# Re-timed S5 and retention side work, and a finer split of the final down-projection, norm and output tail

A Trainium2 kernel in raw Bass, reviewed for correctness before it was run.

## The reference

~~~python
import math
import jax, jax.numpy as jnp
from jax import lax
import numpy as np
D_MODEL = 2048
BATCH = 1
SEQ = 256
DEPTH = 1
CHUNK = 64
RET_WIDTH = D_MODEL // 2
RET_HEADS = 8
RET_HEAD_DIM = RET_WIDTH // RET_HEADS
SSM_WIDTH = D_MODEL - RET_WIDTH
SSM_GROUP = 16
SSM_GROUPS = SSM_WIDTH // SSM_GROUP
SSM_STATE = 64
D_FF = -(-8 * D_MODEL // (3 * 256)) * 256
IN_WIDTH = 4 * RET_WIDTH + SSM_WIDTH
ROPE_BASE = 10000.0
EPS = 1e-6
kernel_name = "hybrid_retention_s5_block"
def rmsnorm(x, g):
    xf = x.astype(jnp.float32)
    y = xf * lax.rsqrt(jnp.mean(xf * xf, axis=-1, keepdims=True) + EPS) * g.astype(jnp.float32)
    return y.astype(x.dtype)
def rope(x, pos):
    dh = x.shape[-1]
    half = dh // 2
    freqs = ROPE_BASE ** (-jnp.arange(half, dtype=jnp.float32) / half)
    ang = pos[:, None] * freqs[None, :]
    cos = jnp.cos(ang)[None, :, None, :]
    sin = jnp.sin(ang)[None, :, None, :]
    xf = x.astype(jnp.float32)
    x1, x2 = xf[..., :half], xf[..., half:]
    return jnp.concatenate([x1 * cos - x2 * sin, x2 * cos + x1 * sin], axis=-1)
def retention_group(q, k, v, g, gn_gain):
    b, s, h, dk = q.shape
    n_chunks = s // CHUNK
    hh = jnp.arange(h, dtype=jnp.float32)
    log_g = jnp.log1p(-(2.0 ** (-5.0 - hh)))
    q = q.reshape(b, n_chunks, CHUNK, h, dk)
    k = k.reshape(b, n_chunks, CHUNK, h, dk) * (dk ** -0.5)
    v = v.astype(jnp.float32).reshape(b, n_chunks, CHUNK, h, dk)
    idx = jnp.arange(CHUNK, dtype=jnp.float32)
    dist = jnp.abs(idx[:, None] - idx[None, :])
    intra_decay = jnp.exp(log_g[:, None, None] * dist)
    scores = jnp.einsum('bnqhd,bnkhd->bnhqk', q, k) * intra_decay
    intra = jnp.einsum('bnhqk,bnkhe->bnqhe', scores, v)
    k_dec = jnp.exp(log_g[None, :] * (CHUNK - 1 - idx)[:, None])
    kv = jnp.einsum('bnchd,bnche->nbhde', k * k_dec[..., None], v)
    chunk_dec = jnp.exp(log_g * CHUNK)[:, None, None]
    def step(state, kv_i):
        return state * chunk_dec + kv_i, state
    _, state_prev = lax.scan(step, jnp.zeros_like(kv[0]), kv)
    q_dec = jnp.exp(log_g[None, :] * (idx + 1.0)[:, None])
    inter = jnp.einsum('bnchd,nbhde->bnche', q * q_dec[..., None], state_prev)
    out = (intra + inter).reshape(b, s, h, dk)
    mu = jnp.mean(out, axis=-1, keepdims=True)
    var = jnp.mean(jnp.square(out - mu), axis=-1, keepdims=True)
    out = ((out - mu) * lax.rsqrt(var + EPS)).reshape(b, s, h * dk) * gn_gain.astype(jnp.float32)
    return jax.nn.silu(g.astype(jnp.float32)) * out
def s5_group(u, a_re, a_im, log_dt, b_re, b_im, c_re, c_im, d_skip, w_glu, b_glu, out_gain):
    b, s, _ = u.shape
    f32 = jnp.float32
    uf = u.astype(f32).reshape(b, s, SSM_GROUPS, SSM_GROUP)
    lam = lax.complex(a_re.astype(f32), a_im.astype(f32))
    dt = jnp.exp(log_dt.astype(f32))[:, None]
    lam_bar = jnp.exp(lam * dt)
    b_c = lax.complex(b_re.astype(f32), b_im.astype(f32))
    b_bar = ((lam_bar - 1.0) / lam)[..., None] * b_c
    bu = lax.complex(jnp.einsum('gpc,bsgc->bsgp', jnp.real(b_bar), uf),
                     jnp.einsum('gpc,bsgc->bsgp', jnp.imag(b_bar), uf))
    a = jnp.broadcast_to(lam_bar, bu.shape)
    def combine(left, right):
        a_l, b_l = left
        a_r, b_r = right
        return a_r * a_l, a_r * b_l + b_r
    _, states = lax.associative_scan(combine, (a, bu), axis=1)
    y = (jnp.einsum('gcp,bsgp->bsgc', c_re.astype(f32), jnp.real(states))
         - jnp.einsum('gcp,bsgp->bsgc', c_im.astype(f32), jnp.imag(states)))
    y = (y + d_skip.astype(f32).reshape(SSM_GROUPS, SSM_GROUP) * uf).reshape(b, s, SSM_WIDTH)
    y1 = jax.nn.gelu(y)
    y = y1 * jax.nn.sigmoid(y1 @ w_glu.astype(f32) + b_glu.astype(f32))
    return rmsnorm(y, out_gain)
def setup_inputs(seed: int = 0) -> dict:
    key = jax.random.key(seed)
    ks = jax.random.split(key, 24)
    f32 = jnp.float32
    L = DEPTH
    def nrm(k, shape, scale):
        return jax.random.normal(k, shape, f32) * scale
    def gain(k, shape):
        return 1.0 + 0.02 * jax.random.normal(k, shape, f32)
    n = jnp.arange(SSM_STATE, dtype=f32)
    return {
        "x": nrm(ks[0], (BATCH, SEQ, D_MODEL), 1.0),
        "norm_mix_g": gain(ks[1], (L, D_MODEL)),
        "w_in": nrm(ks[2], (L, D_MODEL, IN_WIDTH), D_MODEL ** -0.5),
        "ret_gn_g": gain(ks[3], (L, RET_WIDTH)),
        "ssm_a_re": -0.5 + 0.01 * nrm(ks[4], (L, SSM_GROUPS, SSM_STATE), 1.0),
        "ssm_a_im": math.pi * n + 0.01 * nrm(ks[5], (L, SSM_GROUPS, SSM_STATE), 1.0),
        "ssm_log_dt": jax.random.uniform(ks[6], (L, SSM_GROUPS), f32, math.log(1e-3), math.log(1e-1)),
        "ssm_b_re": nrm(ks[7], (L, SSM_GROUPS, SSM_STATE, SSM_GROUP), (2 * SSM_GROUP) ** -0.5),
        "ssm_b_im": nrm(ks[8], (L, SSM_GROUPS, SSM_STATE, SSM_GROUP), (2 * SSM_GROUP) ** -0.5),
        "ssm_c_re": nrm(ks[9], (L, SSM_GROUPS, SSM_GROUP, SSM_STATE), (2 * SSM_STATE) ** -0.5),
        "ssm_c_im": nrm(ks[10], (L, SSM_GROUPS, SSM_GROUP, SSM_STATE), (2 * SSM_STATE) ** -0.5),
        "ssm_d": nrm(ks[11], (L, SSM_WIDTH), 1.0),
        "ssm_w_glu": nrm(ks[12], (L, SSM_WIDTH, SSM_WIDTH), SSM_WIDTH ** -0.5),
        "ssm_b_glu": nrm(ks[13], (L, SSM_WIDTH), 0.01),
        "ssm_out_g": gain(ks[14], (L, SSM_WIDTH)),
        "w_out": nrm(ks[15], (L, D_MODEL, D_MODEL), D_MODEL ** -0.5),
        "norm_ffn_g": gain(ks[16], (L, D_MODEL)),
        "w_gate": nrm(ks[17], (L, D_MODEL, D_FF), D_MODEL ** -0.5),
        "w_up": nrm(ks[18], (L, D_MODEL, D_FF), D_MODEL ** -0.5),
        "w_down": nrm(ks[19], (L, D_FF, D_MODEL), D_FF ** -0.5),
        "norm_final_g": gain(ks[20], (D_MODEL,)),
    }
def reference(x, norm_mix_g, w_in, ret_gn_g, ssm_a_re, ssm_a_im, ssm_log_dt, ssm_b_re, ssm_b_im,
              ssm_c_re, ssm_c_im, ssm_d, ssm_w_glu, ssm_b_glu, ssm_out_g, w_out, norm_ffn_g,
              w_gate, w_up, w_down, norm_final_g):
    b, s, _ = x.shape
    pos = jnp.arange(s, dtype=jnp.float32)
    R = RET_WIDTH
    for l in range(DEPTH):
        h = rmsnorm(x, norm_mix_g[l])
        proj = h @ w_in[l]
        q = rope(proj[..., 0:R].reshape(b, s, RET_HEADS, RET_HEAD_DIM), pos)
        k = rope(proj[..., R:2 * R].reshape(b, s, RET_HEADS, RET_HEAD_DIM), pos)
        v = proj[..., 2 * R:3 * R].reshape(b, s, RET_HEADS, RET_HEAD_DIM)
        g = proj[..., 3 * R:4 * R]
        u = proj[..., 4 * R:]
        y_ret = retention_group(q, k, v, g, ret_gn_g[l])
        y_ssm = s5_group(u, ssm_a_re[l], ssm_a_im[l], ssm_log_dt[l], ssm_b_re[l], ssm_b_im[l],
                         ssm_c_re[l], ssm_c_im[l], ssm_d[l], ssm_w_glu[l], ssm_b_glu[l], ssm_out_g[l])
        mix = jnp.concatenate([y_ret, y_ssm.astype(jnp.float32)], axis=-1).astype(x.dtype)
        x = x + mix @ w_out[l]
        h = rmsnorm(x, norm_ffn_g[l])
        x = x + (jax.nn.silu(h @ w_gate[l]) * (h @ w_up[l])) @ w_down[l]
    return rmsnorm(x, norm_final_g)
_drawn_inputs = setup_inputs
def setup_inputs(seed=0):
    import zlib
    import numpy as np
    out = dict(_drawn_inputs(seed))
    spreads = {}
    factors = {'norm_mix_g': 2.801,
     'ret_gn_g': 54.652,
     'ssm_a_re': 200.0,
     'ssm_b_glu': 45.616,
     'ssm_out_g': 100.96,
     'norm_ffn_g': 18.974,
     'norm_final_g': 23.685,
     'ssm_a_im': 44.008,
     'ssm_log_dt': 45.848,
     'ssm_b_re': 61.48,
     'ssm_b_im': 60.192,
     'ssm_c_re': 60.696,
     'ssm_c_im': 61.384}
    for name, (base, spread) in spreads.items():
        noise = np.random.default_rng([zlib.crc32(name.encode()), seed]).standard_normal(out[name].shape)
        drawn = base * np.exp(spread * noise) if base else spread * noise
        out[name] = __import__('jax').numpy.asarray(drawn.astype(out[name].dtype))
    for name, factor in factors.items():
        out[name] = (out[name] * factor).astype(out[name].dtype)
    return out
~~~

## The kernel before

This version passed the check below.

Parts that the change does not touch are left out, as marked.

~~~python
from contextlib import ExitStack
import numpy as np
import concourse.bass as bass
from concourse import mybir
P = 128
D_MODEL = 2048
SEQ = 256
TOK = SEQ // P
CHUNK = 64
HEADS = 8
HEAD_DIM = 128
RET_W = D_MODEL // 2
GROUPS, STATE, CH = 64, 64, 16
D_FF = -(-8 * D_MODEL // (3 * 256)) * 256
IN_W = 5 * RET_W
KB = D_MODEL // P
NCOL = 512
EPS = 1e-6
LOC, NCH = 8, 32
KH = NCH // TOK
SEEN = SEQ + P
KPAD = 2 * LOC - 1
RAW = 4
SPL = 4
CK = 2 * NCOL
GRP = KB // 2
IN_COLS = [8, 9, 4, 5, 0, 2, 1, 3, 6, 7]
N_IN = len(IN_COLS) * GRP
N_GLU = 8
N_OUT = 16
# ... lines 31 to 34 left out
FG = D_FF // NCOL
LOOP0 = FFN0 + 2 * GRP
TURN = 3 * GRP
# ... lines 38 to 40 left out
ALU = mybir.AluOpType
ACT = mybir.ActivationFunctionType
V_MIX, V_FFN, V_BGLU, V_OUTG, V_RETG, V_SGN, V_TURN, V_COUNT = 0, 16, 32, 40, 48, 56, 58, 59
N_VEC = V_COUNT + 32
VEC_COLS = 128
PAR_COL = VEC_COLS + 2 * SEQ
X_IN = VEC_COLS + 3 * GROUPS + KB * SEQ
BG = 8
NB = GROUPS // BG
HALF = GROUPS // 2
HB = NB // 2
CBUF, TBUF = 3, 2
CL_SLOT = (0, 1, 3, 2, 0, 1, 2, 0)
CL_PRIOR = (None, None, None, None, 0, 1, 3, 4)
PARAM_AT = 9
U_TR = (12, 19)
WB_AT = (13, 15, 18, 20, 22, 24, 26, 28)
TR_AT = (15, 17, 21, 23, 25, 27, 29, 31)
V_AT = (21, 23, 25, 27, 29, 31, 33, 35)
LAST_V_AT = V_AT[-1] + 2
ANGLE_AT = (23, 27)
TURN_AT = (26, 31)
DECAYS_AT = (30, 36)
FACTOR_AT = 29
SCAN_AT = (32, 40)
BACK_AT = (35, 45)
CL_AT = (30, 36, 38, 42, 47, 50, 55, 60)
K_AT = (33, 38, 40, 44, 49, 52, 57, 62)
Y_AT = (43, 47, 49, 53, 57, 65, 67, 71)
K_BANK = (4, 5, 6, 6, 6, 6, 6, 6)
Y_BANK = (7, 7, 7, 7, 7, 6, 6, 6)
QK_AT = tuple(GRP * (gi + 1) + 3 for gi in (4, 5, 6, 7))
QK_TR = (45, 53, 65, 69)
SCORE_AT = (58, 58, 61, 62, 72, 72, 75, 76)
DECAY_AT = (62, 62, 65, 66, 76, 76, 79, 80)
DECAY_LOAD = (55, 55, 65, 66, 70, 71, 80, 81)
HEAD_AT = (61, 62, 65, 66, 75, 76, 78, 79)
STATS_AT = (67, 71, 81, 83)
NORM_AT = (81, 85)
RET_TR = (83, 85)
SG_DUE = 4 + GRP - 1 + 8 * GRP + 5
Y1T_MM = (70, 72, 74, 76)
Y1T_OUT = (74, 76, 78, 80)
Y1T_AT = (79, 84)
GLU_ORDER = ((0, 0), (1, 0), (0, 1), (1, 1), (2, 0), (2, 1), (3, 0), (3, 1))
GLU_END = (3, 4, 6, 8)
SIDE_FIRST = (GLU0 + 3, GLU0 + 4)
SIDE_FIRST_LOW = (GLU0 + 4,)
WARM = 4
SQUARES_AT = 8
LAST_ORDER = ((0, 0), (0, 1), (1, 0), (1, 1), (2, 0), (3, 0), (2, 1), (3, 1))
LAST_BANK = {2: 6, 3: 0}
OUT_PARTS = ((0, slice(0, 1024)), (0, slice(1024, 2048)),
             (1, slice(0, 512)), (1, slice(512, 1024)), (1, slice(1024, 1536)))
def build(nc, A, out):
    ctx = ExitStack()
    def sb(name, shape, dt=F32):
        return ctx.enter_context(nc.sbuf_tensor(name, shape, dt))
    def overlay(*layers):
        made, size = {}, 0
        for layer in layers:
            with ExitStack() as scope:
                for name, shape, dt in layer:
                    made[name] = scope.enter_context(nc.sbuf_tensor(name, shape, dt))
                size = max(size, sum(4 * int(np.prod(s[1:])) for _, s, _ in layer))
        sb("room_" + layers[0][0][0], [P, size // 4])
        return made
    def sem(name):
        return ctx.enter_context(nc.semaphore(name))
    with ctx:
        raw = sb("raw", [P, RAW, CK])
        w_hi = sb("w_hi", [P, SPL, CK], F32R)
        w_lo = sb("w_lo", [P, SPL, CK], F32R)
        actA_hi = sb("actA_hi", [P, 8, SEQ], F32R)
        actA_lo = sb("actA_lo", [P, 8, SEQ], F32R)
        m = overlay(
            [("actB_hi", [P, 8, SEQ], F32R), ("actB_lo", [P, 8, SEQ], F32R)],
            [("ffT_hi", [P, 4, SEQ], F32R), ("ffT_lo", [P, 4, SEQ], F32R), ("ff_act", [P, TOK, NCOL], F32)],
        )
        actB_hi, actB_lo, ffT_hi, ffT_lo, ff_act = (m[k] for k in ("actB_hi", "actB_lo", "ffT_hi", "ffT_lo", "ff_act"))
        m = overlay([("x2", [P, TOK, D_MODEL], F32)],
                    [("state", [P, GROUPS, NCH], F32), ("swapped", [P, GROUPS, NCH], F32)],
                    [("below_kT", [P, GROUPS, NCH], F32), ("kT", [P, HEADS, SEQ], F32)],
                    [("warm", [P, NCOL], F32)])
        x2, state, swapped, kT, warm = (m[k] for k in ("x2", "state", "swapped", "kT", "warm"))
        m = overlay([("qT", [P, HEADS, SEQ], F32)], [("u_tok", [P, TOK, 1024], F32)],
                    [("cosA", [P, HALF, NCH], F32), ("sinA", [P, HALF, NCH], F32)])
        qT, u_tok, cosA, sinA = m["qT"], m["u_tok"], m["cosA"], m["sinA"]
        ret = qT
        m = overlay([("u_loc", [P, GROUPS, NCH], F32)],
                    [("ffE_hi", [P, 4, SEQ], F32R), ("ffE_lo", [P, 4, SEQ], F32R)])
        u_loc, ffE_hi, ffE_lo = (m[k] for k in ("u_loc", "ffE_hi", "ffE_lo"))
        m = overlay(
            [("v", [P, TOK, RET_W], F32), ("sg", [P, TOK, RET_W], F32)],
            [("below_uT", [P, TOK, RET_W], F32), ("uT", [P, 8, SEQ], F32)],
            [("below_cosB", [P, TOK, RET_W], F32), ("cosB", [P, HALF, NCH], F32), ("sinB", [P, HALF, NCH], F32)],
            [("below_y1", [P, TOK, RET_W], F32), ("y1", [P, 2, LOC, HB, 2, CH], F32)],
            [("x_tok", [P, TOK, D_MODEL], F32)],
            [("g_final", [P, D_MODEL], F32)],
        )
        v, sg, uT, x_tok, g_final = (m[k] for k in ("v", "sg", "uT", "x_tok", "g_final"))
# ... lines 142 to 196 left out
        ps = ctx.enter_context(nc.psum_tensor("ps", [P, 8, NCOL], F32))
        R_MIX, R_SSM, R_FFN, R_FIN = range(4)
        u_dram = nc.dram_tensor("u_scratch", (RET_W, SEQ), F32, kind="Internal").ap()
        k_dram = nc.dram_tensor("k_scratch", (NB, 2, P, KPAD * CH), F32, kind="Internal").ap()
# ... lines 201 to 221 left out
        S = {n: sem(n) for n in names}
# ... lines 223 to 267 left out
        def _(sp):
            def load(n, src, turn=None):
# ... lines 270 to 274 left out
                glu = turn is None and GLU0 <= n < RET0
                sp.dma_start((raw4 if glu else raw2)[:, slot], src).then_inc(d_raw[slot], 16)
            def load_decay(h):
                if h < 2:
# ... lines 279 to 282 left out
            def before(n):
# ... lines 284 to 305 left out
                if n == GLU0 + 9:
                    sp.wait_ge(S["y1T_mm"], 4)
                    sp.wait_ge(S["score_mm"], HEADS)
                    sp.dma_start(x2[:], A["x_tok"]).then_inc(d_xres, 16)
            for n in range(LOOP0):
                before(n)
# ... lines 312 to 330 left out
            for i, (t, at) in enumerate(OUT_PARTS):
                sp.wait_ge(S["fin_ready"], i + 1)
                sp.dma_start(out[:, t, at], x_gain[:, t, at]).then_inc(d_out, 16)
            sp.wait_ge(d_out, 16 * (len(OUT_PARTS) + 1))
        @block.scalar
        def _(act):
# ... lines 337 to 381 left out
            def side(n):
                gi, r = divmod(n - 4 - (GRP - 1), GRP)
                if n in (11, 12):
# ... lines 385 to 388 left out
                    nc.scalar.activation(ps[:, 4:8], x_tok[:, t].rearrange("p (a b) -> p a b", a=4), ACT.Square,
                                         accum_out=ss[:, R_MIX, t:t + 1]).then_inc(S["ss_ready"], 1)
                if n == 24:
                    act.wait_ge(d_c, 16)
# ... lines 393 to 402 left out
                if 0 <= evac < len(IN_COLS):
                    gi = evac
                    c = IN_COLS[gi]
                    if gi == 0:
                        act.wait_ge(S["rstd_mix_ready"], 1)
                    act.wait_ge(S["pe_done"], GRP * (gi + 1))
                    for t in range(TOK):
                        src = ps[:, 2 * (gi % 2) + t]
# ... lines 411 to 418 left out
                        else:
# ... lines 420 to 422 left out
                            if t == 0 and gi > 4:
                                act.wait_ge(S["qr_ready"], gi - 4)
                        if gi == 8 and t == 0:
                            act.wait_ge(S["y1T_mm"], 4)
# ... lines 427 to 529 left out
            def glu_half(q):
                act.wait_ge(S["zT_ready"], q + 1)
                nc.scalar.activation(sqT[:, 4 * q:4 * q + 4], zT[:, 4 * q:4 * q + 4], ACT.Square
                                     ).then_inc(S["sqT_ready"], 1)
                for c in range(4):
# ... lines 535 to 551 left out
            def x2_square(c):
                act.wait_ge(S["cols_added"], 5 + c)
                for t in range(TOK):
                    if c or t:
                        act.wait_ge(S["x2_sq"], 2 * c + t)
                    nc.scalar.activation(sqT[:, 0:2].rearrange("p a s -> p (a s)"),
                                         x2[:, t, NCOL * c:NCOL * (c + 1)], ACT.Square,
                                         accum_out=ss4[:, 0, c, t:t + 1]).then_inc(S["x2_sq"], 1)
            for n in range(FFN0 + GRP + 4):
                if n < KB // 2:
# ... lines 562 to 568 left out
            def silu(chunks):
                act.wait_ge(S["pe_done"], chunks)
                for t in range(TOK):
                    nc.scalar.activation(ff_act[:, t], ps[:, t], ACT.Silu, scale=rstd[:, R_FFN, t:t + 1]
                                         ).then_inc(S["silu_ready"], 1)
            def ffT_high(count):
                act.wait_ge(S["ffT_mm"], count)
                nc.scalar.activation(ffT_hi[:].rearrange("p (a b) s -> p a (b s)", a=2), ps[:, 4:6], ACT.Copy
                                     ).then_inc(S["ffT_hi_ready"], 1)
            act.wait_ge(S["rstd_ffn_ready"], 1)
            silu(FFN0 + GRP)
            for n in range(FFN0 + GRP + 4, LOOP0 + SPL):
                high(n)
            def turn(j, last=False):
                for c in range(SPL, TURN + SPL):
                    high(None, turn=j, at=LOOP0 + c)
                    if c == GRP + SPL - 1:
                        ffT_high(j + 1)
                        silu(j * TURN + (LOOP0 + GRP))
                    if last and c == 2 * GRP + 8:
                        act.wait_ge(S["ffT_mm"], FG)
                        nc.scalar.activation(ffE_hi[:].rearrange("p (a b) s -> p a (b s)", a=2), ps[:, 0:2], ACT.Copy
                                             ).then_inc(S["ffT_hi_ready"], 1)
            with act.Fori(0, FG - 2) as j:
                turn(j)
            turn(FG - 2, last=True)
            for c in range(SPL, GRP):
                high(TAIL0 + c)
            for i, (c, t) in enumerate(LAST_ORDER):
                act.wait_ge(S["last_added"], i + 1)
                if i:
                    act.wait_ge(S["fin_sq"], i)
                nc.scalar.activation(y1T[:, 0:2].rearrange("p a s -> p (a s)"),
                                     x2[:, t, NCOL * c:NCOL * (c + 1)], ACT.Square,
                                     accum_out=ss4[:, 1, c, t:t + 1]).then_inc(S["fin_sq"], 1)
            act.wait_ge(S["gain_done"], 6)
            act.wait_ge(S["rstd_fin_ready"], 2)
            at = slice(NCOL * 3, NCOL * 4)
            nc.scalar.activation(x_gain[:, 1, at], x_gain[:, 1, at], ACT.Copy, scale=rstd[:, R_FIN, 1:2]
                                 ).then_inc(S["fin1_ready"], 1)
            act.wait_ge(S["fin1_ready"], 1)
            act.dma_start(out[:, 1, at], x_gain[:, 1, at]).then_inc(d_out, 16)
        @block.vector
        def _(dve):
            steps = [0]
            def link(ins):
                steps[0] += 1
                ins.then_inc(S["dve_step"], 1)
                dve.wait_ge(S["dve_step"], steps[0])
            tt, ts, stt = nc.vector.tensor_tensor, nc.vector.tensor_scalar, nc.vector.scalar_tensor_tensor
            def low(n, turn=None, at=None):
                if turn is None:
                    dve.wait_ge(S["high_done"], n + 1)
                    s = n
                else:
                    s = at
                    dve.wait_ge(S["high_done"], turn * TURN + (s + 1))
                tt(w_lo[:, s % SPL], raw[:, s % RAW], w_hi[:, s % SPL].bitcast(F32), ALU.subtract
                   ).then_inc(S["low_done"], 1)
            nc.vector.memset(warm[:], 0.0).then_inc(S["warm_ready"], 1)
            def xl(r):
                dve.wait_ge(S["xh_ready"], 2 * r + 2)
# ... lines 631 to 637 left out
            MAGIC = 12582912.0
# ... lines 639 to 644 left out
            def angles():
                dve.wait_ge(d_xT[1], 16)
                dve.wait_ge(S["dt_ready"], 1)
                link(tt(scr[:, 2], a_im, scr[:, 0], ALU.mult))
                link(ts(scr[:, 3], scr[:, 2], 1 / (2 * np.pi), MAGIC, ALU.mult, ALU.add))
                link(ts(scr[:, 3], scr[:, 3], -MAGIC, None, ALU.add))
                link(stt(scr[:, 8], scr[:, 3], -C1, scr[:, 2], ALU.mult, ALU.add))
                link(stt(scr[:, 11], scr[:, 3], -C2, scr[:, 8], ALU.mult, ALU.add))
                link(stt(scr[:, 10], scr[:, 3], -C3, scr[:, 11], ALU.mult, ALU.add))
                ts(scr[:, 4], scr[:, 10], -3.1415925, 3.1415925, ALU.max, ALU.min).then_inc(S["trig_in_ready"], 1)
                link(ts(scr[:, 11], scr[:, 10], LOC / (2 * np.pi), None, ALU.mult))
                link(ts(scr[:, 3], scr[:, 11], MAGIC, None, ALU.add))
                link(stt(scr[:, 2], scr[:, 3], -MAGIC, scr[:, 11], ALU.add, ALU.subtract))
            def complex_mul(o_r, o_i, x_r, x_i, y_r, y_i, t_r, t_i):
# ... lines 659 to 664 left out
            def s5_params():
# ... lines 666 to 668 left out
                link(tt(scr[:, 8], sinh, sinh, ALU.mult))
                link(ts(scr[:, 8], scr[:, 8], -2.0, 1.0, ALU.mult, ALU.add))
                nc.vector.memset(pr[:, 0], 1.0)
                nc.vector.memset(pi[:, 0], 0.0)
                tt(pr[:, 1], mag, scr[:, 8], ALU.mult)
                link(tt(pi[:, 1], mag, sin, ALU.mult))
                link(ts(scr[:, 8], pr[:, 1], -1.0, None, ALU.add))
                tt(scr[:, 10], scr[:, 8], a_re, ALU.mult)
                tt(scr[:, 11], pi[:, 1], a_im, ALU.mult)
# ... lines 678 to 705 left out
            def of_groups(x, b, n):
                return x[:, s5_group(b)].unsqueeze(2).to_broadcast([P, BG, n, CH])
            def of_powers(x, b, first, n):
                return x[:, first:first + n, s5_group(b)].rearrange("p d g -> p g d").unsqueeze(3).to_broadcast(
                    [P, BG, n, CH])
# ... lines 711 to 824 left out
            def y1_low(q):
                dve.wait_ge(S["y1T_hi_ready"], q + 1)
                hi, lo = y1T_parts[q]
                tt(lo[:], y1T[:, 4 * q:4 * q + 4], hi[:].bitcast(F32), ALU.subtract).then_inc(S["y1T_lo_ready"], 1)
            def glu_half(q):
                dve.wait_ge(S["sig_ready"], 4 * q + 4)
                at = slice(4 * q, 4 * q + 4)
                tt(zT[:, at], zT[:, at], y1T[:, at], ALU.mult).then_inc(S["zT_ready"], 1)
                dve.wait_ge(S["ssm_hi"], 4 * q + 4)
                dve.wait_ge(S["zT_ready"], q + 1)
# ... lines 835 to 849 left out
            def out_col_ret(c):
# ... lines 851 to 854 left out
                b0 = 2 * (c % 2)
                tt(cols, ps[:, b0:b0 + 2], cols, ALU.add).then_inc(S["cols_added"], 1)
            def out_col_ssm(c):
                if c == 0:
# ... lines 859 to 876 left out
            def down_col(chunks, before, c):
# ... lines 878 to 880 left out
                cols = x2[:, :, NCOL * c:NCOL * (c + 1)]
                tt(cols, ps[:, b0:b0 + 2], cols, ALU.add).then_inc(S["cols_added"], 1)
            def side(n):
                if n == 3:
# ... lines 885 to 935 left out
                if n == RET0 + SQUARES_AT + 5:
                    dve.wait_ge(S["ssq_mm"], 1)
                    ts(ss[:, R_SSM], ps[:, 4, 0:TOK], 1 / RET_W, EPS, ALU.mult, ALU.add).then_inc(S["ssq_ready"], 1)
                c, r = divmod(n - (RET0 + 7), 4)
                if r == 0 and 0 <= c < 4:
                    out_col_ret(c)
                if r == 0 and 4 <= c < 8:
                    out_col_ssm(c - 4)
                c, r = divmod(n - (SSM0 + 9), 4)
                if r == 0 and 0 <= c < 4:
                    h2_low(c)
# ... lines 947 to 957 left out
            def turn(j, last=False):
                for c in range(SPL, TURN + SPL):
# ... lines 960 to 964 left out
                    if last and c == 2 * GRP + 8:
                        dve.wait_ge(S["ffT_hi_ready"], FG)
                        tt(ffE_lo[:].rearrange("p (a b) s -> p a (b s)", a=2), ps[:, 0:2],
                           ffE_hi[:].rearrange("p (a b) s -> p a (b s)", a=2).bitcast(F32), ALU.subtract
                           ).then_inc(S["ffT_lo_ready"], 1)
                    if c >= 2 * GRP + 5 and c % 2:
                        col = (c - 2 * GRP - 5) // 2
                        down_col(j * TURN + (LOOP0 + 2 * GRP + 2 * col + 2), j * 4 + (col + 5), col)
            with dve.Fori(0, FG - 2) as j:
                turn(j)
            turn(FG - 2, last=True)
            def add_col(col):
                at = slice(NCOL * col, NCOL * (col + 1))
                dve.wait_ge(S["pe_done"], TAIL0 + 2 * col + 2)
                dve.wait_ge(S["cols_added"], 4 * (FG - 1) + col + 5)
                for t in range(TOK):
                    tt(x2[:, t, at], ps[:, 6 - 2 * (col % 2) + t], x2[:, t, at], ALU.add
                       ).then_inc(S["last_added"], 1)
            def gain_col(col):
                at = slice(NCOL * col, NCOL * (col + 1))
                dve.wait_ge(S["last_added"], 2 * col + 2)
                tt(x_gain[:, :, at], x2[:, :, at], g_final[:, at].unsqueeze(1).to_broadcast([P, TOK, NCOL]),
                   ALU.mult).then_inc(S["gain_done"], 1)
            def finish_part(i):
                col, t = LAST_ORDER[i]
                at = slice(NCOL * col, NCOL * (col + 1))
                dve.wait_ge(S["last_mm"], i - 3)
                if i == 4:
                    dve.wait_ge(S["cols_added"], 4 * FG + 4)
                tt(x2[:, t, at], ps[:, LAST_BANK[col] + t], x2[:, t, at], ALU.add).then_inc(S["last_added"], 1)
                dve.wait_ge(S["last_added"], i + 1)
                tt(x_gain[:, t, at], x2[:, t, at], g_final[:, at], ALU.mult).then_inc(S["gain_done"], 1)
            def scale_parts(which):
                dve.wait_ge(S["gain_done"], 4 + 2 * which)
                dve.wait_ge(S["rstd_fin_ready"], which + 1)
                for t, at in OUT_PARTS:
                    if t == which:
                        ts(x_gain[:, t, at], x_gain[:, t, at], rstd[:, R_FIN, t:t + 1], None, ALU.mult
                           ).then_inc(S["fin_ready"], 1)
            dve.wait_ge(d_gfin, 16)
            low(TAIL0 + 4)
            low(TAIL0 + 5)
            add_col(0)
            gain_col(0)
            low(TAIL0 + 6)
            add_col(1)
            low(TAIL0 + 7)
            gain_col(1)
            finish_part(4)
            finish_part(5)
            scale_parts(0)
            finish_part(6)
            finish_part(7)
            scale_parts(1)
        @block.gpsimd
        def _(pool):
            steps = [0]
            def link(ins):
                steps[0] += 1
                ins.then_inc(S["pool_step"], 1)
                pool.wait_ge(S["pool_step"], steps[0])
            tt, ts = nc.gpsimd.tensor_tensor, nc.gpsimd.tensor_scalar
            def rsqrt(dst, src, ready, width=TOK):
                tt(dst, src, half[:, 0:width], ALU.pow).then_inc(ready, 1)
            pool.wait_ge(S["table_ready"], 1)
            nc.gpsimd.memset(half[:], -0.5)
            nc.gpsimd.memset(ones[:], 1.0)
            nc.gpsimd.memset(decays[:, :, 0], 0.0)
            nc.gpsimd.memset(kst_w[:, 0, :, 0:LOC - 1], 0.0)
            nc.gpsimd.memset(kst_w[:, 1, :, 0:LOC - 1], 0.0).then_inc(S["const_ready"], 1)
            link(nc.gpsimd.memset(e_tile, float(np.e)))
            pool.wait_ge(d_xT[1], 16)
            tt(scr[:, 0], e_tile, par[:, 2], ALU.pow).then_inc(S["dt_ready"], 1)
            pool.wait_ge(S["dt_ready"], 1)
            link(tt(scr[:, 1], par[:, 0], scr[:, 0], ALU.mult))
            tt(scr[:, 5], e_tile, scr[:, 1], ALU.pow).then_inc(S["pow_ready"], 1)
            pool.wait_ge(S["ss_ready"], 2)
            link(ts(ss[:, R_MIX], ss[:, R_MIX], 1 / D_MODEL, EPS, ALU.mult, ALU.add))
            rsqrt(rstd[:, R_MIX], ss[:, R_MIX], S["rstd_mix_ready"])
            pool.wait_ge(S["pe_done"], 1)
            nc.gpsimd.memset(state[:, :, 0], 0.0)
            nc.gpsimd.memset(swapped[:, :, 0], 0.0).then_inc(S["zero_ready"], 1)
            def u_local(h):
                pool.wait_ge(S["u_copied"], h + 1)
                pool.dma_start(u_dram[HALF * CH * h:HALF * CH * (h + 1)].rearrange("(b r) p -> r b p", r=P),
                               uT[:, 4 * h:4 * h + 4]).then_inc(d_uTst[h], 16)
                pool.wait_ge(d_uTst[h], 16)
                groups = slice(HALF * h, HALF * (h + 1))
                for i in range(LOC):
                    pool.dma_start(u_loc[i * CH:(i + 1) * CH, groups],
                                   u_dram.rearrange("(g c) (i k) -> i c g k", c=CH, k=NCH)[LOC - 1 - i, :, groups]
                                   ).then_inc(d_u[h], 16)
            def swap(h):
                x, y = state_half(h)
                for a in range(2):
                    pool.dma_start(y[STATE * a:STATE * (a + 1)], x[STATE * (1 - a):STATE * (2 - a)]
                                   ).then_inc(d_swap_back[h], 16)
            def store_k(b):
                pool.wait_ge(S["kst_ready"], b + 1)
                pool.dma_start(k_dram[b].rearrange("h p w -> p h w"), kst[:, b % 2]).then_inc(d_kst[b % 2], 16)
            def load_k(b):
                pool.wait_ge(d_kst[b % 2], 16 * (b // 2 + 1))
                if b == 0:
                    pool.wait_ge(S["wb_mm"], NB)
                if b >= TBUF:
                    pool.wait_ge(S["y_mm"], b - TBUF + 1)
                for i in range(LOC):
                    pool.dma_start(k_tab[i * CH:(i + 1) * CH, b % TBUF],
                                   k_dram[b].rearrange("h (q r) w -> r (h q) w", r=2 * CH)[0:CH, :, i * CH:i * CH + P]
                                   ).then_inc(d_ktab[b % TBUF], 16)
            for h in range(2):
                u_local(h)
            pool.wait_ge(S["scanned"], 1)
            swap(0)
            store_k(0)
            load_k(0)
            pool.wait_ge(S["scanned"], 2)
            swap(1)
            store_k(1)
            load_k(1)
            for b in range(2, 6):
                store_k(b)
                load_k(b)
            for q in range(2):
                if q == 0:
                    for b in range(6, NB):
                        store_k(b)
                        load_k(b)
                pool.wait_ge(S["bn_ready"], q + 1)
                at = slice(8 * q, 8 * q + 8)
                link(ts(rv[:, at], mv[:, at, 1], 1.0, EPS, ALU.mult, ALU.add))
                rsqrt(rret[:, at], rv[:, at], S["rret_ready"], 8)
            pool.wait_ge(S["ssq_ready"], 1)
            rsqrt(rstd[:, R_SSM], ss[:, R_SSM], S["rstd_ssm_ready"])
            for c in range(1, 4):
                pool.wait_ge(S["x2_sq"], 2 * c + 2)
                link(tt(ss4[:, 0, 0], ss4[:, 0, 0], ss4[:, 0, c], ALU.add))
            link(ts(ss[:, R_FFN], ss4[:, 0, 0], 1 / D_MODEL, EPS, ALU.mult, ALU.add))
            rsqrt(rstd[:, R_FFN], ss[:, R_FFN], S["rstd_ffn_ready"])
            pool.wait_ge(S["fin_sq"], 4)
            link(tt(ss4[:, 1, 0], ss4[:, 1, 0], ss4[:, 1, 1], ALU.add))
            for t in range(TOK):
                one = slice(t, t + 1)
                pool.wait_ge(S["fin_sq"], 5 + 2 * t)
                link(tt(ss4[:, 1, 0, one], ss4[:, 1, 0, one], ss4[:, 1, 2, one], ALU.add))
                pool.wait_ge(S["fin_sq"], 6 + 2 * t)
                link(tt(ss[:, R_FIN, one], ss4[:, 1, 0, one], ss4[:, 1, 3, one], ALU.add))
                link(ts(ss[:, R_FIN, one], ss[:, R_FIN, one], 1 / D_MODEL, EPS, ALU.mult, ALU.add))
                rsqrt(rstd[:, R_FIN, one], ss[:, R_FIN, one], S["rstd_fin_ready"], 1)
        @block.tensor
        def _(pe):
            mm, tr = nc.tensor.matmul, nc.tensor.transpose
            def three(o, x_hi, x_lo, h, l, first, last):
                mm(o, x_hi, h, start=first, stop=False)
                mm(o, x_hi, l, start=False, stop=False)
                return mm(o, x_lo, h, start=False, stop=last)
            def column_chunk(n, s, blocks, banks, first, last):
                for k in range(2):
                    at = slice(NCOL * k, NCOL * (k + 1))
                    hi, lo = blocks[k]
                    for t in range(TOK):
                        tok = slice(P * t, P * (t + 1))
                        ins = three(ps[:, banks + t], hi[:, tok], lo[:, tok], w_hi[:, s, at], w_lo[:, s, at],
                                    first and k == 0, last and k == 1)
                        if 2 * k + t == 3:
                            ins.then_inc(S["pe_done"], 1)
            def ready(n, turn=None):
                pe.wait_ge(S["low_done"], n + 1 if turn is None else turn * TURN + (n + 1))
            def act_pair(kb):
                return [(act_block(kb + k, 0), act_block(kb + k, 1)) for k in range(2)]
            def h2_pair(kb):
                return [(h2(kb + k, 0), h2(kb + k, 1)) for k in range(2)]
            def ff_pair(hi, lo, kb):
# ... lines 1138 to 1161 left out
            def k_tables(b):
# ... lines 1163 to 1170 left out
                for g in range(BG):
                    h, q = divmod(g, 4)
                    gg = BG * b + g
                    ins = mm(ps[32 * q:32 * q + 32, K_BANK[b], P * h:P * (h + 1)],
# ... lines 1175 to 1343 left out
            for n in range(N_IN):
# ... lines 1345 to 1347 left out
                if i == 0 and gi >= 2:
                    pe.wait_ge(S["proj_free"], 2 * gi - 2)
                ready(n)
                column_chunk(n, n % SPL, act_pair(2 * i), 2 * (gi % 2), i == 0, i == GRP - 1)
                side(n)
            for n in range(GLU0, RET0):
# ... lines 1354 to 1361 left out
                for k in range(4):
                    hi, lo = (x[:, k] for x in y1T_parts[half_])
                    for j in range(2):
                        at = slice(SEQ * k + P * j, SEQ * k + P * (j + 1))
                        o = ps[:, 2 * (pair % 2) + j, 0:SEQ]
                        first, last = half_ == 0 and k == 0, half_ == 1 and k == 3
                        mm(o, w_hi[:, n % SPL, at], hi, start=first, stop=False)
                        mm(o, w_hi[:, n % SPL, at], lo, start=False, stop=False)
                        ins = mm(o, w_lo[:, n % SPL, at], hi, start=False, stop=last)
                ins.then_inc(S["pe_done"], 1)
                side(n)
            for n in range(RET0, FFN0):
                idx, i = divmod(n - RET0, 4)
                c, part = idx % 4, idx // 4
                if i == 0 and idx >= 2:
# ... lines 1377 to 1386 left out
            for n in range(FFN0, LOOP0):
                up, i = divmod(n - FFN0, GRP)
                if n == FFN0:
                    pe.wait_ge(S["cols_added"], 7)
# ... lines 1391 to 1397 left out
            def turn(j, final=False):
                for c in range(TURN):
                    part, i = divmod(c, GRP)
                    if c == 0:
                        pe.wait_ge(S["silu_ready"], (j + 1) * 2)
# ... lines 1403 to 1406 left out
                    ready(LOOP0 + c, turn=j)
                    if part < 2:
                        column_chunk(None, c % SPL, h2_pair(2 * i), 2 * part, i == 0, i == GRP - 1)
                    else:
                        col, k = divmod(i, 2)
                        if k == 0 and col >= 2:
                            pe.wait_ge(S["cols_added"], j * 4 + (7 + col))
                        column_chunk(None, c % SPL, ff_pair(ffT_hi, ffT_lo, 2 * k), 6 - 2 * (col % 2), k == 0, k == 1)
                    if final and c == 2 * GRP + 4:
                        ff_transposes(FG, 0)
                    if c == GRP - 1:
                        pe.wait_ge(S["cols_added"], j * 4 + 8)
                        ff_transposes(j + 1)
            with pe.Fori(0, FG - 2) as j:
                turn(j)
            turn(FG - 2, final=True)
            for i in range(GRP // 2):
                col, k = divmod(i, 2)
                if k == 0:
                    pe.wait_ge(S["cols_added"], 4 * (FG - 1) + 7 + col)
                if i == 0:
                    pe.wait_ge(S["ffT_lo_ready"], FG)
                ready(TAIL0 + i)
                column_chunk(None, i % SPL, ff_pair(ffE_hi, ffE_lo, 2 * k), 6 - 2 * (col % 2), k == 0, k == 1)
            for i, (col, t) in enumerate(LAST_ORDER[4:]):
                tok = slice(P * t, P * (t + 1))
                if i == 0:
                    pe.wait_ge(S["last_added"], 2)
                for k in range(4):
                    n = TAIL0 + 2 * col + k // 2
                    if t == 0 and k % 2 == 0:
                        ready(n)
                    at = slice(NCOL * (k % 2), NCOL * (k % 2 + 1))
                    ins = three(ps[:, LAST_BANK[col] + t], ffE_hi[:, k, tok], ffE_lo[:, k, tok],
                                w_hi[:, n % SPL, at], w_lo[:, n % SPL, at], k == 0, k == 3)
                ins.then_inc(S["last_mm"], 1)
SSM_ORDER = np.arange(RET_W).reshape(2, 8, 4, CH).transpose(0, 2, 1, 3).reshape(-1)
def _time_order():
    return (LOC * np.arange(NCH).reshape(TOK, 1, KH) + np.arange(LOC)[:, None]).reshape(-1)
def _constants():
    time = _time_order()
    f32 = np.float32
    h = np.arange(HEADS, dtype=np.float64)
    log_g = np.log1p(-(2.0 ** (-5.0 - h)))
    n, m = time[None, :], time[:, None]
    seen = (n // CHUNK >= m // CHUNK)
    dist = np.abs(n - m)
    decay = np.where(seen, np.exp(log_g[:, None, None] * dist), 0.0) * HEAD_DIM ** -0.5
    decay = np.concatenate([decay[:, :P], decay[:, P:, P:]], 2)
    hd = HEAD_DIM // 2
    freqs = f32(10000.0) ** (-np.arange(hd, dtype=f32) / f32(hd))
    ang = (time.astype(f32)[:, None] * freqs[None, :]).astype(np.float64)
    rope = np.stack([np.concatenate([np.cos(ang)] * 2, 1), np.concatenate([-np.sin(ang), np.sin(ang)], 1)], 1)
    rope = rope.reshape(TOK, P, 2, HEAD_DIM).transpose(1, 0, 2, 3)
    eye16 = np.zeros((P, CH))
    for q in range(4):
        eye16[32 * q:32 * q + CH] = np.eye(CH)
    sign = np.concatenate([-np.ones(STATE), np.ones(STATE)])[:, None]
    return [np.ascontiguousarray(a, dtype=f32) for a in (decay, rope, eye16, np.eye(P), sign)]
def kernel(**inputs):
# ... lines 1467 to 1473 left out
    a["ssm_b_glu"], a["ssm_out_g"] = a["ssm_b_glu"][:, SSM_ORDER], a["ssm_out_g"][:, SSM_ORDER]
    def cols(name):
        return a[name].reshape(-1, P).T
    def stack(re, im, axes):
# ... lines 1478 to 1481 left out
    xT = x.T.reshape(KB, P, SEQ).transpose(1, 0, 2)
    vec = np.concatenate([cols("norm_mix_g"), cols("norm_ffn_g"), cols("ssm_b_glu"), cols("ssm_out_g"),
                          cols("ret_gn_g"), sign, -sign, -6.283185 * sign,
                          np.broadcast_to(np.arange(NCH, dtype=np.float32), (P, NCH))], 1)
    par = np.concatenate([np.concatenate([a[n][0].T] * 2, 0) for n in ("ssm_a_re", "ssm_a_im")]
                         + [np.broadcast_to(a["ssm_log_dt"][0], (P, GROUPS))], 1)
    arrays = {
        "x_in": np.concatenate([vec, np.zeros((P, VEC_COLS - N_VEC), np.float32), xT[:, :2].reshape(P, -1), par,
                                xT[:, 2:].reshape(P, -1)], 1),
        "x_tok": x.reshape(TOK, P, D_MODEL).transpose(1, 0, 2),
        "bc": np.stack([stack("ssm_b_re", "ssm_b_im", b), stack("ssm_b_im", "ssm_b_re", b),
                        stack("ssm_c_re", "ssm_c_im", c), stack("ssm_c_im", "ssm_c_re", c)], 1),
        "dsk": dsk.reshape(P, GROUPS // 4),
        "g_final": np.broadcast_to(a["norm_final_g"], (P, D_MODEL)),
        "decay": decay, "rope": rope, "eye16": eye16, "ident": ident,
    }
# ... lines 1498 to 1501 left out
    A = {n: nc.dram_tensor("in_" + n, x.shape, mybir.dt.from_np(x.dtype), kind="ExternalInput").ap()
         for n, x in arrays.items()}
    out = nc.dram_tensor("out", (P, TOK, D_MODEL), F32, kind="ExternalOutput").ap()
    build(nc, A, out)
    r = run_bass_kernel_spmd(nc, [{"in_" + n: x for n, x in arrays.items()}], core_ids=[0])
    y = r.results[0]["out"].transpose(1, 0, 2).reshape(SEQ, D_MODEL)[np.argsort(_time_order())]
    return np.ascontiguousarray(y).reshape(1, SEQ, D_MODEL)
~~~

## The change

The change shifts several side jobs in the input-projection phase (the second back-rotation, the fourth S5 block's tables and outputs, the first two q/k rotations and transposes), so that they collide less with each other. At the end of the kernel it halves the last 512-column tile of token block 1, so that the residual add, square sum and gain of the first half overlap the matmuls of the second half. The extra partial square sum goes into the old `ss4[:, 0, 0]` slot and is folded into the mean with one more Pool instruction. The output of token block 1 is re-cut so that DVE scales columns 0–1279 and ACT scales 1280–2047.

~~~diff
--- before.py
+++ after.py
@@ -62,16 +62,16 @@
 TURN_AT = (26, 31)
 DECAYS_AT = (30, 36)
 FACTOR_AT = 29
 SCAN_AT = (32, 40)
-BACK_AT = (35, 45)
-CL_AT = (30, 36, 38, 42, 47, 50, 55, 60)
-K_AT = (33, 38, 40, 44, 49, 52, 57, 62)
-Y_AT = (43, 47, 49, 53, 57, 65, 67, 71)
+BACK_AT = (35, 43)
+CL_AT = (30, 36, 38, 45, 47, 50, 55, 60)
+K_AT = (33, 38, 40, 46, 49, 52, 57, 62)
+Y_AT = (43, 47, 49, 55, 57, 65, 67, 71)
 K_BANK = (4, 5, 6, 6, 6, 6, 6, 6)
 Y_BANK = (7, 7, 7, 7, 7, 6, 6, 6)
-QK_AT = tuple(GRP * (gi + 1) + 3 for gi in (4, 5, 6, 7))
-QK_TR = (45, 53, 65, 69)
+QK_AT = (48, 53, 59, 67)
+QK_TR = (50, 55, 65, 69)
 SCORE_AT = (58, 58, 61, 62, 72, 72, 75, 76)
 DECAY_AT = (62, 62, 65, 66, 76, 76, 79, 80)
 DECAY_LOAD = (55, 55, 65, 66, 70, 71, 80, 81)
 HEAD_AT = (61, 62, 65, 66, 75, 76, 78, 79)
@@ -87,12 +87,14 @@
 SIDE_FIRST = (GLU0 + 3, GLU0 + 4)
 SIDE_FIRST_LOW = (GLU0 + 4,)
 WARM = 4
 SQUARES_AT = 8
-LAST_ORDER = ((0, 0), (0, 1), (1, 0), (1, 1), (2, 0), (3, 0), (2, 1), (3, 1))
+LAST_ORDER = tuple((t, slice(NCOL * c, NCOL * (c + 1))) for c, t in ((0, 0), (0, 1), (1, 0), (1, 1), (2, 0), (3, 0), (2, 1))
+                   ) + ((1, slice(1536, 1792)), (1, slice(1792, 2048)))
+LAST_SUM = ((1, 0), (1, 0), (1, 1), (1, 1), (1, 2), (1, 3), (1, 2), (1, 3), (0, 0))
 LAST_BANK = {2: 6, 3: 0}
-OUT_PARTS = ((0, slice(0, 1024)), (0, slice(1024, 2048)),
-             (1, slice(0, 512)), (1, slice(512, 1024)), (1, slice(1024, 1536)))
+OUT_PARTS = ((0, slice(0, 1024)), (0, slice(1024, 2048)), (1, slice(0, 640)), (1, slice(640, 1280)))
+ACT_PART = slice(1280, 2048)
 def build(nc, A, out):
     ctx = ExitStack()
     def sb(name, shape, dt=F32):
         return ctx.enter_context(nc.sbuf_tensor(name, shape, dt))
@@ -593,18 +595,19 @@
                 turn(j)
             turn(FG - 2, last=True)
             for c in range(SPL, GRP):
                 high(TAIL0 + c)
-            for i, (c, t) in enumerate(LAST_ORDER):
+            for i, (t, at) in enumerate(LAST_ORDER):
                 act.wait_ge(S["last_added"], i + 1)
                 if i:
                     act.wait_ge(S["fin_sq"], i)
-                nc.scalar.activation(y1T[:, 0:2].rearrange("p a s -> p (a s)"),
-                                     x2[:, t, NCOL * c:NCOL * (c + 1)], ACT.Square,
-                                     accum_out=ss4[:, 1, c, t:t + 1]).then_inc(S["fin_sq"], 1)
-            act.wait_ge(S["gain_done"], 6)
+                kind, slot = LAST_SUM[i]
+                nc.scalar.activation(y1T[:, 0:2].rearrange("p a s -> p (a s)")[:, 0:at.stop - at.start],
+                                     x2[:, t, at], ACT.Square,
+                                     accum_out=ss4[:, kind, slot, t:t + 1]).then_inc(S["fin_sq"], 1)
+            act.wait_ge(S["gain_done"], 7)
             act.wait_ge(S["rstd_fin_ready"], 2)
-            at = slice(NCOL * 3, NCOL * 4)
+            at = ACT_PART
             nc.scalar.activation(x_gain[:, 1, at], x_gain[:, 1, at], ACT.Copy, scale=rstd[:, R_FIN, 1:2]
                                  ).then_inc(S["fin1_ready"], 1)
             act.wait_ge(S["fin1_ready"], 1)
             act.dma_start(out[:, 1, at], x_gain[:, 1, at]).then_inc(d_out, 16)
@@ -985,18 +988,19 @@
                 dve.wait_ge(S["last_added"], 2 * col + 2)
                 tt(x_gain[:, :, at], x2[:, :, at], g_final[:, at].unsqueeze(1).to_broadcast([P, TOK, NCOL]),
                    ALU.mult).then_inc(S["gain_done"], 1)
             def finish_part(i):
-                col, t = LAST_ORDER[i]
-                at = slice(NCOL * col, NCOL * (col + 1))
+                t, at = LAST_ORDER[i]
+                col, first = divmod(at.start, NCOL)
                 dve.wait_ge(S["last_mm"], i - 3)
                 if i == 4:
                     dve.wait_ge(S["cols_added"], 4 * FG + 4)
-                tt(x2[:, t, at], ps[:, LAST_BANK[col] + t], x2[:, t, at], ALU.add).then_inc(S["last_added"], 1)
+                tt(x2[:, t, at], ps[:, LAST_BANK[col] + t, first:first + at.stop - at.start], x2[:, t, at], ALU.add
+                   ).then_inc(S["last_added"], 1)
                 dve.wait_ge(S["last_added"], i + 1)
                 tt(x_gain[:, t, at], x2[:, t, at], g_final[:, at], ALU.mult).then_inc(S["gain_done"], 1)
             def scale_parts(which):
-                dve.wait_ge(S["gain_done"], 4 + 2 * which)
+                dve.wait_ge(S["gain_done"], 4 + 3 * which)
                 dve.wait_ge(S["rstd_fin_ready"], which + 1)
                 for t, at in OUT_PARTS:
                     if t == which:
                         ts(x_gain[:, t, at], x_gain[:, t, at], rstd[:, R_FIN, t:t + 1], None, ALU.mult
@@ -1014,8 +1018,9 @@
             finish_part(5)
             scale_parts(0)
             finish_part(6)
             finish_part(7)
+            finish_part(8)
             scale_parts(1)
         @block.gpsimd
         def _(pool):
             steps = [0]
@@ -1104,14 +1109,18 @@
             pool.wait_ge(S["fin_sq"], 4)
             link(tt(ss4[:, 1, 0], ss4[:, 1, 0], ss4[:, 1, 1], ALU.add))
             for t in range(TOK):
                 one = slice(t, t + 1)
+                mean = ss[:, R_FIN, one]
                 pool.wait_ge(S["fin_sq"], 5 + 2 * t)
                 link(tt(ss4[:, 1, 0, one], ss4[:, 1, 0, one], ss4[:, 1, 2, one], ALU.add))
                 pool.wait_ge(S["fin_sq"], 6 + 2 * t)
-                link(tt(ss[:, R_FIN, one], ss4[:, 1, 0, one], ss4[:, 1, 3, one], ALU.add))
-                link(ts(ss[:, R_FIN, one], ss[:, R_FIN, one], 1 / D_MODEL, EPS, ALU.mult, ALU.add))
-                rsqrt(rstd[:, R_FIN, one], ss[:, R_FIN, one], S["rstd_fin_ready"], 1)
+                link(tt(mean, ss4[:, 1, 0, one], ss4[:, 1, 3, one], ALU.add))
+                link(ts(mean, mean, 1 / D_MODEL, EPS, ALU.mult, ALU.add))
+                if t:
+                    pool.wait_ge(S["fin_sq"], 9)
+                    link(ts(mean, ss4[:, 0, 0, one], 1 / D_MODEL, mean, ALU.mult, ALU.add))
+                rsqrt(rstd[:, R_FIN, one], mean, S["rstd_fin_ready"], 1)
         @block.tensor
         def _(pe):
             mm, tr = nc.tensor.matmul, nc.tensor.transpose
             def three(o, x_hi, x_lo, h, l, first, last):
@@ -1427,18 +1436,20 @@
                 if i == 0:
                     pe.wait_ge(S["ffT_lo_ready"], FG)
                 ready(TAIL0 + i)
                 column_chunk(None, i % SPL, ff_pair(ffE_hi, ffE_lo, 2 * k), 6 - 2 * (col % 2), k == 0, k == 1)
-            for i, (col, t) in enumerate(LAST_ORDER[4:]):
+            for i, (t, cols) in enumerate(LAST_ORDER[4:]):
                 tok = slice(P * t, P * (t + 1))
+                col, start = divmod(cols.start, NCOL)
+                width = cols.stop - cols.start
                 if i == 0:
                     pe.wait_ge(S["last_added"], 2)
                 for k in range(4):
                     n = TAIL0 + 2 * col + k // 2
                     if t == 0 and k % 2 == 0:
                         ready(n)
-                    at = slice(NCOL * (k % 2), NCOL * (k % 2 + 1))
-                    ins = three(ps[:, LAST_BANK[col] + t], ffE_hi[:, k, tok], ffE_lo[:, k, tok],
+                    at = slice(NCOL * (k % 2) + start, NCOL * (k % 2) + start + width)
+                    ins = three(ps[:, LAST_BANK[col] + t, start:start + width], ffE_hi[:, k, tok], ffE_lo[:, k, tok],
                                 w_hi[:, n % SPL, at], w_lo[:, n % SPL, at], k == 0, k == 3)
                 ins.then_inc(S["last_mm"], 1)
 SSM_ORDER = np.arange(RET_W).reshape(2, 8, 4, CH).transpose(0, 2, 1, 3).reshape(-1)
 def _time_order():
~~~

## The check

The check is the build for the chip, then a run in the instruction-level simulator with its race detector on. The run must end, and the outputs must be finite and agree with the reference within bounds. The ways it can end:

A. it passes
B. a data race: two accesses to the same memory (SBUF, PSUM or DRAM) that nothing orders, a PSUM bank conflict among them
C. a semaphore race: a wait that different increments can meet, or an increment or clear that is not ordered with a wait and can change what the wait sees
D. deadlock or hang: instructions wait on each other for ever, whether the build finds the cycle, the simulator stops, or the run times out
E. NaN or inf turns up in an output or on the way
F. wrong values: finite, but they differ from the reference by more than the check allows
G. a read of memory that was never written or still holds another tile's data, or an access out of bounds
H. the build refuses the kernel: no space, an operand or instruction that the hardware rules do not allow, or a check of the builder such as low-precision accumulation
I. the chip stops the program with an error

## The review, before the run

**PSUM in the tail (highest risk).** `LAST_ORDER[4:]` now has five groups. With `LAST_BANK = {2: 6, 3: 0}` and `ps[:, LAST_BANK[col] + t, start:start + width]` they land as follows:
- (t0, col 2): bank 6
- (t0, col 3): bank 0
- (t1, col 2): bank 7
- (t1, 1536:1792): bank 1, columns 0:256
- (t1, 1792:2048): bank 1, columns 256:512

Before the change each group had its own bank. Now the last two share bank 1 over all 128 partitions.

PE ends the fourth group with `ins.then_inc(S["last_mm"], 1)`, which brings the count to 4. It then starts the fifth group at once. The only wait in that loop is `last_added >= 2` at `i == 0`, and `ready(n)` is skipped for t = 1.

DVE's `finish_part(7)` waits `last_mm >= 4` and then reads `ps[:, 1, 0:256]`. PE meanwhile issues 12 matmuls into `ps[:, 1, 256:512]`, the first with `start=True`. No semaphore makes PE wait for that read, and DVE does not wait for the fifth group.

The columns are disjoint, but the Trainium skill's PSUM page says a TensorE write and a VectorE read in the same bank and quadrant collide whatever the columns. It also says a starting matmul clears written-bits over the whole 2 KiB bank. The values would survive, because the first half's group is closed and only bits are cleared. The access pair is still an unordered bank conflict. It is also likely to overlap in time: DVE wakes on the increment that precedes the fifth group. This place deserves the least trust.

**Earlier bank uses in the tail.** `add_col(0)` reads banks 6 and 7, and PE waits `last_added >= 2` before reusing them. Banks 0 and 1 held the ffE transposes, read before `ffT_lo_ready` reaches FG. Both are safe.

**Semaphore counts.**
- `last_added`: 2+2+5 = 9. ACT waits up to 9, `finish_part(8)` waits 9.
- `last_mm`: 5 increments. The waits `i - 3` run 1..5.
- `gain_done`: 2+5 = 7. `4 + 3 * which` gives 4 and 7, ACT waits 7.
- `fin_sq`: 9 increments. Pool waits 4, 5, 6, 7, 8, 9, matching the order of the parts.
- `fin_ready`: 4 increments for 4 SP parts.
- `d_out`: four SP DMAs and one ACT DMA = 80 = `16 * (4 + 1)`.

All counts close.

**`ss4[:, 0, 0]` reuse.** Pool's last read of the FFN sum is linked before `rstd_ffn_ready`. ACT waits for that before the first `silu`, well before the ninth square. Slots (1,3) and (0,0) for t = 1 are distinct. Safe, given that `accum_out` overwrites, as the earlier squares suggest.

**Mean arithmetic.** For t = 1, `mean` holds sum/D + EPS without the last half-tile. The added `ts(mean, ss4[:, 0, 0, one], 1 / D_MODEL, mean, ...)` adds last/D, linked on both sides. The [P,1] scalar in the same place as the output is one element per partition. Correct.

**Output coverage.** Token block 1 is cut 0:640, 640:1280 and 1280:2048, with no overlap between DVE and ACT.

**Weights and shapes.** `at` is `NCOL * (k % 2) + start` with width 256 and stays inside each half chunk. The scratch view is cut to the same width.

**Schedule constants.** `QK_AT[0] = 48` precedes the gi = 5 evacuation near n = 51, which waits `qr_ready >= 1`. QK_TR 55 to SCORE 58 keeps the margin of 3 that 69 to 72 has. BACK at 43 releases `cosB` and `swapped` earlier, which helps the `y1` and `kT` overlays. K(3) at 46 and K(4) at 49 share bank 6 three steps apart, as 49 and 52 already did.

The tight spot is `CL_AT[6] = 55` if it waits on block 3 through `CL_PRIOR`, with `Y_AT[3]` now also 55. That is fine if DVE does `low(55)` before its side work, but the loop is not shown, so a small chance of deadlock remains.

A 0.22, B 0.62, C 0.02, D 0.06, E 0.01, F 0.03, G 0.02, H 0.01, I 0.01

Forecast: B.

## The result

The version failed with a data race.

~~~text
PsumBankConflict: PSUM bank conflict (core 0): DVE READ(ps) and the earlier PE WRITE(ps) both use PSUM bank 1, partitions 0-31, and nothing orders them: the earlier instruction is PE instruction #5316 and engine DVE is only synchronized with PE instructions through #5304. Two engines may not access one 2048-byte PSUM bank within the same 32-partition quadrant at the same time, reads included and whether or not their bytes overlap (here partitions 0-127 on PE and 0-127 on DVE): the bank is one single-ported RAM per partition and the hardware does not arbitrate. On trn2 the NEFF runs to completion and NRT reports TRAINIUM_NC_ERROR_TYPE_PSUM_COLLISION (NRT_EXEC_COMPLETED_WITH_ERR, code 1004), a colliding read can return corrupted data and a colliding Activation or DVE write is mostly dropped; measured for every pairing of a PE write, an Activation read or write and a DVE read or write in one block, clean across quadrants and across banks. Order the two with a semaphore wait, or put them on different banks. (neuron-cc's scheduler fences such pairs, in a pass concourse does not run; Tile serializes the accesses to each PSUM bank.)
Prior Instruction I-6284 :  PE Matmult out=[dt.float32@ps_set+768:[[4096, 128], [1, 256]]] in=[dt.float32r@w_hi_set+3840:[[4096, 128], [1, 256]], dt.float32r@ffE_lo_set+896:[[1024, 128], [1, 128]]] start_tensor_calc=False stop_tensor_calc=True tile_size=(128, 128) tile_position=(0, 0)  update:S[last_mm]++1
Current Instruction I-2640 : DVE TensorTensor wait:S[last_mm]>=4 out=[dt.float32@x2_set+3584:[[4096, 128], [1, 256]]] in=[dt.float32@ps_set+512:[[4096, 128], [1, 256]], dt.float32@x2_set+3584:[[4096, 128], [1, 256]]] op=AluOpType.add  update:S[last_added]++1
~~~

## The repair

A later version passed the same check. Against the failing version:

~~~diff
--- before.py
+++ after.py
@@ -85,19 +85,19 @@
 GLU_ORDER = ((0, 0), (1, 0), (0, 1), (1, 1), (2, 0), (2, 1), (3, 0), (3, 1))
 GLU_END = (3, 4, 6, 8)
 SIDE_FIRST = (GLU0 + 3, GLU0 + 4)
 SIDE_FIRST_LOW = (GLU0 + 4,)
 WARM = 4
 SQUARES_AT = 8
 LAST_ORDER = tuple((t, slice(NCOL * c, NCOL * (c + 1))) for c, t in ((0, 0), (0, 1), (1, 0), (1, 1), (2, 0), (3, 0), (2, 1))
                    ) + ((1, slice(1536, 1792)), (1, slice(1792, 2048)))
 LAST_SUM = ((1, 0), (1, 0), (1, 1), (1, 1), (1, 2), (1, 3), (1, 2), (1, 3), (0, 0))
-LAST_BANK = {2: 6, 3: 0}
+LAST_BANK = (6, 0, 7, 1, 2)
 OUT_PARTS = ((0, slice(0, 1024)), (0, slice(1024, 2048)), (1, slice(0, 640)), (1, slice(640, 1280)))
 ACT_PART = slice(1280, 2048)
 def build(nc, A, out):
     ctx = ExitStack()
     def sb(name, shape, dt=F32):
         return ctx.enter_context(nc.sbuf_tensor(name, shape, dt))
     def overlay(*layers):
         made, size = {}, 0
         for layer in layers:
@@ -984,23 +984,22 @@
                     tt(x2[:, t, at], ps[:, 6 - 2 * (col % 2) + t], x2[:, t, at], ALU.add
                        ).then_inc(S["last_added"], 1)
             def gain_col(col):
                 at = slice(NCOL * col, NCOL * (col + 1))
                 dve.wait_ge(S["last_added"], 2 * col + 2)
                 tt(x_gain[:, :, at], x2[:, :, at], g_final[:, at].unsqueeze(1).to_broadcast([P, TOK, NCOL]),
                    ALU.mult).then_inc(S["gain_done"], 1)
             def finish_part(i):
                 t, at = LAST_ORDER[i]
-                col, first = divmod(at.start, NCOL)
                 dve.wait_ge(S["last_mm"], i - 3)
                 if i == 4:
                     dve.wait_ge(S["cols_added"], 4 * FG + 4)
-                tt(x2[:, t, at], ps[:, LAST_BANK[col] + t, first:first + at.stop - at.start], x2[:, t, at], ALU.add
+                tt(x2[:, t, at], ps[:, LAST_BANK[i - 4], 0:at.stop - at.start], x2[:, t, at], ALU.add
                    ).then_inc(S["last_added"], 1)
                 dve.wait_ge(S["last_added"], i + 1)
                 tt(x_gain[:, t, at], x2[:, t, at], g_final[:, at], ALU.mult).then_inc(S["gain_done"], 1)
             def scale_parts(which):
                 dve.wait_ge(S["gain_done"], 4 + 3 * which)
                 dve.wait_ge(S["rstd_fin_ready"], which + 1)
                 for t, at in OUT_PARTS:
                     if t == which:
                         ts(x_gain[:, t, at], x_gain[:, t, at], rstd[:, R_FIN, t:t + 1], None, ALU.mult
@@ -1442,19 +1441,19 @@
                 col, start = divmod(cols.start, NCOL)
                 width = cols.stop - cols.start
                 if i == 0:
                     pe.wait_ge(S["last_added"], 2)
                 for k in range(4):
                     n = TAIL0 + 2 * col + k // 2
                     if t == 0 and k % 2 == 0:
                         ready(n)
                     at = slice(NCOL * (k % 2) + start, NCOL * (k % 2) + start + width)
-                    ins = three(ps[:, LAST_BANK[col] + t, start:start + width], ffE_hi[:, k, tok], ffE_lo[:, k, tok],
+                    ins = three(ps[:, LAST_BANK[i], 0:width], ffE_hi[:, k, tok], ffE_lo[:, k, tok],
                                 w_hi[:, n % SPL, at], w_lo[:, n % SPL, at], k == 0, k == 3)
                 ins.then_inc(S["last_mm"], 1)
 SSM_ORDER = np.arange(RET_W).reshape(2, 8, 4, CH).transpose(0, 2, 1, 3).reshape(-1)
 def _time_order():
     return (LOC * np.arange(NCH).reshape(TOK, 1, KH) + np.arange(LOC)[:, None]).reshape(-1)
 def _constants():
     time = _time_order()
     f32 = np.float32
     h = np.arange(HEADS, dtype=np.float64)
~~~

## Which parts matter

Each of these was run through the same check:

- only the part of the repair at lines 94 to 94 (from `LAST_BANK = {2: 6, 3: 0}`) of the failing version: was refused by the build ("IndexError: index 8 for dimension 1 is out of range [0, 8) for [128, 8, 512]. Note bass does not support negative indexing. /   line 1516, in kernel: build(nc, A, out) /   line 614, in build: @block.vector")
- the repair without its part at lines 993 to 993 (from `col, first = divmod(at.start, NCOL)`) of the failing version: passed the check
- the repair without its part at lines 1451 to 1451 (from `ins = three(ps[:, LAST_BANK[col] + t, start:start + width], ffE_hi[:, `) of the failing version: was refused by the build ("IndexError: index 8 for dimension 1 is out of range [0, 8) for [128, 8, 512]. Note bass does not support negative indexing. /   line 1515, in kernel: build(nc, A, out) /   line 1122, in build: @block.tensor")

## Why

**The fault.** The change splits the last tile of token block 1 into two groups, `(1, slice(1536, 1792)), (1, slice(1792, 2048))`. It still picks the bank by column tile and token block, `LAST_BANK[col] + t`. Both slices give `col` = 3 and t = 1, so both use bank 0 + 1 = 1. `start` is 0 for the first and 256 for the second. Before the change, the four groups had banks 6, 0, 7 and 1, one each.

**The order of events.**
1. PE closes its fourth group in bank 1, columns 0:256. `ins.then_inc(S["last_mm"], 1)` brings the count to 4.
2. PE goes on to the fifth group without waiting for DVE. `last_added` is awaited only at `i == 0`, and `ready(n)` is called only for `t == 0`.
3. The fifth group writes bank 1, columns 256:512, in 4 × 3 = 12 matmuls.
4. DVE, in `finish_part(7)`, waits `last_mm` for 7 − 3 = 4 and reads bank 1, columns 0:256.

Nothing orders steps 3 and 4.

**The message fits.** The DVE instruction reads `ps_set+512`, which is bank 1, column 0. It writes `x2_set+3584` = 2048 + 1536, and it waits `S[last_mm]>=4`. The PE instruction writes `ps_set+768`, which is bank 1, column 256. Its `ffE_lo_set+896` = 3 × 256 + 128 is k = 3 of token block 1. It carries `stop_tensor_calc=True` and the update of `last_mm`, so it is the last matmul of the fifth group. DVE is synchronized through #5304 and the write is #5316. The gap of 12 is exactly the fifth group.

**The repair.** `LAST_BANK = (6, 0, 7, 1, 2)` is indexed by group, by `LAST_BANK[i]` on PE and `LAST_BANK[i - 4]` on DVE. The fifth group now writes bank 2, and `finish_part(7)` reads bank 1. Each `finish_part` reads its group's bank after that group's last matmul. This cures the fault rather than hiding it, because the shared bank is gone and the overlap of matmul and add is kept.

**What the part runs decide.**
- The tuple alone is refused. The old expression `LAST_BANK[col] + t` gives 7 + 1 = 8 for column tile 2 of token block 1.
- The repair without the new PE line is refused with the same index. The PE index therefore has to change together with the table.
- The first run failed inside `@block.vector`, which shows that the DVE index must change as well.
- The repair without its part at `col, first = divmod(at.start, NCOL)` passed. Removing that line is tidying.

Starting each output at column 0 (`0:width`) instead of `start` is not what separates the banks. Keeping `start` in bank 2 is not run.

The moved schedule constants, `LAST_SUM`, the reuse of `ss4[:, 0, 0]`, `OUT_PARTS` and `ACT_PART` stand unchanged in the version that passed. They have nothing to do with the fault.

**Other cures, not run.** PE could wait for `last_added` to reach 8 before the fifth group, or `finish_part(7)` could wait for `last_mm` to reach 5. Either would order the pair. The first would give up the overlap of the add with the fifth group's matmuls, the second also that of the square sum and the gain.

**Not settled.** The message shows a missing order, not how often the two accesses overlap in time. The lines that read bank 2 earlier in the last turn are left out. That they are ordered before the fifth group rests on the repaired version passing.

## On a chip

It can do harm on a chip: the Trainium skill's PSUM page (PSUM — Partial Sum Buffer) reports that a TensorE write and a VectorE read in one bank and quadrant at the same time raise `PSUM_COLLISION`, status 1004, even at disjoint columns, and that the colliding read mostly returns wrong data. Whether this pair meets in time depends on how late DVE reaches `finish_part(7)`, and no chip run is shown.

## The review in hindsight

The forecast and the cause were right. The deciding step was to list the bank of every group in `LAST_ORDER[4:]`, which put the last two in bank 1, and then to look for a PE wait on DVE's read and find none. It also did not let the disjoint columns excuse the pair.

One supporting sentence is weaker than it reads: "It is also likely to overlap in time: DVE wakes on the increment that precedes the fifth group." That assumes DVE is already waiting there. In the code, `scale_parts(0)` and `finish_part(6)` come before `finish_part(7)`, and `scale_parts(0)` waits for `rstd_fin_ready`, a chain through ACT and Pool. DVE may arrive later than that increment. The tool names the twelfth matmul of the fifth group as the earlier instruction, which suggests a late arrival without proving it. The verdict did not need the sentence, since the missing order was enough.

The chance kept for deadlock concerned schedule constants that the passing version keeps unchanged.

## What to carry to other kernels

When one matmul output tile is split so that its first part can be drained while the second part is computed, give each part its own PSUM bank and check that earlier uses of that bank are ordered before it, or make one engine wait for the other. Disjoint columns of one bank are not separate: where two engines use them in the same quadrant and nothing orders the two, the check refuses it, and the Trainium skill's PSUM page says the chip does not arbitrate it. After such a split, recount the table that maps groups to banks: an index built from column tile and token block cannot tell two halves of one tile apart.
